# A change to a kernel

A Trainium2 kernel in Tile. Each change is traced through the code before it is run; then its result is given, and at the end why.

## The inputs

From the reference program:

~~~python
D_MODEL = 1024
BATCH = 1
SEQ = 512
DEPTH = 2
LRU_WIDTH = D_MODEL // 2
LRU_BLOCKS = 8
LRU_BLOCK = LRU_WIDTH // LRU_BLOCKS
CONV_WIDTH = 4
LRU_C = 8.0
RET_HEADS = 8
RET_DIM = 64
RET_WIDTH = RET_HEADS * RET_DIM
RET_CHUNK = 128
RET_THETA = 10000.0
AB_IN = 2 * LRU_WIDTH + 4 * RET_WIDTH
AB_OUT = LRU_WIDTH + RET_WIDTH
NSA_HEADS = 16
NSA_KV_GROUPS = 4
NSA_HEAD_DIM = 64
NSA_REP = NSA_HEADS // NSA_KV_GROUPS
KV_WIDTH = NSA_KV_GROUPS * NSA_HEAD_DIM
CMP_LEN = 32
CMP_STRIDE = 16
SLC_LEN = 64
SLC_TOPK = 16
WINDOW = 512
NSA_QBLOCK = 32
ROPE_THETA = 500000.0
ROT_DIM = NSA_HEAD_DIM // 4
NSA_IN = NSA_HEADS * NSA_HEAD_DIM + 6 * KV_WIDTH + 3 * NSA_HEADS
FFN_HIDDEN = ((8 * D_MODEL // 3 + 255) // 256) * 256
EPS = 1e-6
NEG = -1e30
BIG = 1e30
N_EVEN = (DEPTH + 1) // 2
N_ODD = DEPTH // 2
kernel_name = 'hybrid_rglru_retention_nsa'
~~~

The reference program's inputs, by name, type and shape:

~~~text
x: float32 [1, 512, 1024]
attn_norm: float32 [2, 1024]
ab_w_in: float32 [1, 1024, 3072]
conv_w: float32 [1, 4, 512]
conv_b: float32 [1, 512]
gate_a_w: float32 [1, 8, 64, 64]
gate_a_b: float32 [1, 512]
gate_x_w: float32 [1, 8, 64, 64]
gate_x_b: float32 [1, 512]
lru_lambda: float32 [1, 512]
ab_w_out: float32 [1, 1024, 1024]
nsa_w_in: float32 [1, 1024, 2608]
cmp_pe_k: float32 [1, 32, 64]
cmp_k_w1: float32 [1, 2048, 64]
cmp_k_w2: float32 [1, 64, 64]
cmp_pe_v: float32 [1, 32, 64]
cmp_v_w1: float32 [1, 2048, 64]
cmp_v_w2: float32 [1, 64, 64]
nsa_w_out: float32 [1, 1024, 1024]
ffn_norm: float32 [2, 1024]
ffn_w1: float32 [2, 1024, 2816]
ffn_w3: float32 [2, 1024, 2816]
ffn_w2: float32 [2, 2816, 1024]
final_norm: float32 [1024]
~~~

## The kernel

This version passes the check below. Parts that the changes do not touch are left out, as marked.

~~~python
# ... lines 1 to 4 stand in the diff
from concourse import mybir
F32 = mybir.dt.float32
F32R = mybir.dt.float32r
AF = mybir.ActivationFunctionType
ALU = mybir.AluOpType
AX = mybir.AxisListType
PSUM = bass.MemoryType.PSUM
P = 128
D = 1024
S = 512
NT = S // P
KD = D // P
LW = 512
RH = 8
RD = 64
H = 16
G = 4
R = 4
DH = 64
FH = 2816
NH = FH // P
CL = 32
CS = 16
NC = (S - CL) // CS + 1
# ... lines 29 to 35 stand in the diff
        e = ctx.enter_context
        self.const = e(tc.tile_pool(name="const", bufs=1))
# ... lines 38 to 52 stand in the diff
        return self.gr.tile(shape, dt, tag="g2", name=name)
    def s1(self, shape, name, dt=F32):
        return self.sm.tile(shape, dt, tag="sm", name=name)
    def psA(self, name):
        return self.pa.tile([P, 512], F32, tag="a", name=name)
    def psB(self, name):
        return self.pb.tile([P, 512], F32, tag="b", name=name)
    def psC(self, name):
        return self.pc.tile([P, 512], F32, tag="c", name=name)
# ... lines 62 to 99 stand in the diff
        return hi, lo
    def put_hg(self, hg, k, h, gcol):
        nc = self.nc
# ... lines 103 to 108 stand in the diff
        nc = self.nc
        if k == 0:
            nc.scalar.activation(self.acc[:, c], h, AF.Square)
            return
        sq = self.g2([P, S], name="sq")[:, c]
# ... lines 114 to 117 left out
    def stat_r(self, tiles=range(NT), last=None):
        nc = self.nc
        n = len(tiles)
        ps = self.psC("ps_stat")
        for j, part in enumerate([self.acc] if last is None else [self.acc, last]):
            for i, t in enumerate(tiles):
                nc.tensor.matmul(ps[:, i:i + 1], part[:, t * P:(t + 1) * P] if j == 0 else part[:, i * P:(i + 1) * P], self.ones[:, 0:1], start=(j == i == 0),
                                 stop=(i == n - 1 and (j == 1 or last is None)))
        ms = self.s1([P, NT], "ms")[:, 0:n]
        nc.vector.tensor_scalar(ms, ps[:, 0:n], 1.0 / D, EPS, op0=ALU.mult, op1=ALU.add)
        r = self.const.tile([P, NT], F32, tag="rtok", name="rtok", bufs=2)[:, 0:n]
        nc.gpsimd.tensor_tensor(r, ms, self.mhalf[:, 0:n], op=ALU.pow)
        return r
    def stat_bc(self, r):
        n = r.shape[1]
        pb = self.psC("ps_rbc")
# ... lines 134 to 136 left out
    def stat_rb(self, r):
        rb = self.const.tile([P, S], F32, tag="rbc", name="rbc", bufs=1)
        self.nc.scalar.copy(rb, self.stat_bc(r))
        return rb
# ... lines 141 to 144 left out
        self.ones = c.tile([P, 8], F32, name="ones")
# ... lines 146 to 155 left out
        self.gain = [v[:, 8 * i:8 * i + 8] for i in range(5)]
# ... lines 157 to 160 left out
        self.ident = c.tile([P, P], F32, name="ident")
# ... lines 162 to 168 left out
        def take(n):
            nonlocal o
            t = self.tab[:, o:o + n]
            o += n
            return t
# ... lines 174 to 187 left out
    def softplus(self):
        nc = self.nc
        V = nc.vector
# ... lines 191 to 193 left out
        V.tensor_tensor(az, z, self.lam, op=ALU.max)
# ... lines 195 to 197 left out
        V.tensor_scalar(den, ex, 2.0, None, op0=ALU.add)
        V.reciprocal(den, den)
        V.tensor_tensor(s, ex, den, op=ALU.mult)
        V.tensor_tensor(s2, s, s, op=ALU.mult)
        terms = 9
# ... lines 203 to 206 left out
        V.tensor_tensor(acc, acc, s, op=ALU.mult)
        V.tensor_scalar(rel, z, 0.0, None, op0=ALU.max)
        V.scalar_tensor_tensor(acc, acc, 2.0, rel, op0=ALU.mult, op1=ALU.add)
        p4, m8 = t("p4"), t("m8")
        V.tensor_scalar(p4, acc, 4.0, None, op0=ALU.mult)
        V.tensor_scalar(m8, acc, -8.0, None, op0=ALU.mult)
        return p4, m8
# ... lines 214 to 220 stand in the diff
        self.setup()
        hg = self.new_hg()
# ... lines 223 to 246 stand in the diff
                T.matmul(px[m], wl[:, c], HH(k), start=False, stop=False)
                T.matmul(px[m], wh[:, c], HL(k), start=False, stop=(k == KD - 1))
            if k == KD - 2:
                r = self.stat_r()
        rb = self.stat_rb(r)
# ... lines 252 to 256 left out
        for m in range(4):
# ... lines 258 to 263 left out
            for ax, dst, bias in ((0, tt, self.gab), (1, iv, self.gxb)):
                pg = self.psC("ps_gate")
                T.matmul(pg, self.gw[m // 2][:, m % 2, ax, :], c, start=True, stop=True)
                last = A.activation(dst[:, m, :], pg, AF.Sigmoid, bias=bias[:, m:m + 1])
        rdec = {}
        for nm, dec in (("q", self.qdec), ("k", self.kdec)):
            t = self.const.tile([P, NT, RH], F32, name="rdec_" + nm)
# ... lines 271 to 292 stand in the diff
                    b = self.g2([P, S], name="b_qk")
                    bv, ev, dv = (x.rearrange("p (h z d) -> p h z d", z=2, d=32) for x in (b, e, dst[:, t, :]))
                    sn = self.rsin[:, t:t + 1, :].broadcast_to([P, RH, 32])
                    for z in range(2):
                        V.tensor_tensor(bv[:, :, z, :], ev[:, :, 1 - z, :], sn, op=ALU.mult)
                    for z, op in ((0, ALU.subtract), (1, ALU.add)):
                        V.tensor_tensor(dv[:, :, z, :], dv[:, :, z, :], bv[:, :, z, :], op=op)
                yield t
        def lru():
            es = []
            for m in range(4):
# ... lines 304 to 312 left out
                V.tensor_scalar(t, t, -1.0, 1.0, op0=ALU.mult, op1=ALU.add)
                yield
            for m in range(4):
                e, t, u = es[m], tt[:, m, :], iv[:, m, :]
                self.after(A.activation(e, e, AF.Sqrt, scale=-1.0), tanh)
                Q.tensor_tensor(u, u, e, op=ALU.mult)
# ... lines 319 to 339 stand in the diff
            Q.tensor_tensor(y, y, xc[:, m, :], op=ALU.mult)
            A.copy(lruH[:, m, :], y)
            V.tensor_tensor(lruL[:, m, :], y, lruH[:, m, :].bitcast(F32), op=ALU.subtract)
        for _ in project("g"):
            pass
        h = self.h = [self.b8([P, 4, S], name="h") for _ in range(2)]
        for k in range(KD):
            nc.sync.dma_start(h[k // 4][:, k % 4, :], a["xT"][k])
        ret = self.retention_out(oT, tok["g"])
# ... lines 349 to 365 stand in the diff
    def retention_core(self, tok):
        nc = self.nc
        V, A, Q, T = nc.vector, nc.scalar, nc.gpsimd, nc.tensor
        zs = None
        for t in range(NT):
            qt, kt, vt = (tok[n][:, t, :] for n in "qkv")
            tr = {}
            for n, src in (("q", qt), ("k", kt)):
                pt = self.psC("ps_tr")
# ... lines 375 to 379 left out
            for par in range(2):
# ... lines 381 to 384 left out
                sx = self.g2([P, 4, P], name="sT")
# ... lines 386 to 419 left out
    def retention_out(self, o, g):
        nc = self.nc
        V, A, Q, T = nc.vector, nc.scalar, nc.gpsimd, nc.tensor
        retH = self.b8([P, 4, S], F32R, name="retH")
        retL = self.b8([P, 4, S], F32R, name="retL")
        for t in range(NT):
            Q.tensor_tensor(g[:, t, :], g[:, t, :], o[:, t, :], op=ALU.mult)
            pt = self.psC("ps_tr")
            for p in range(4):
                T.transpose(pt[:, p * P:(p + 1) * P], g[:, t, p * P:(p + 1) * P], self.ident)
            p4 = pt.rearrange("p (a b) -> p a b", a=4)
            oh, ol = retH[:, :, t * P:(t + 1) * P], retL[:, :, t * P:(t + 1) * P]
            A.copy(oh, p4)
            V.tensor_tensor(ol, p4, oh.bitcast(F32), op=ALU.subtract)
        return retH, retL
    def after(self, inst, dep):
        self.tc.add_manual_dep(
# ... lines 437 to 506 stand in the diff
                pass
            late = self.final(c, last)
        for _ in late:
            pass
        return hn
    def rope(self, x, n, cos, sin):
        V, Q = self.nc.vector, self.nc.gpsimd
# ... lines 514 to 518 left out
        V.tensor_tensor(c, v, cs, op=ALU.mult)
        V.tensor_tensor(s, v, sn, op=ALU.mult)
# ... lines 521 to 523 left out
        self.nc.scalar.activation(dst, src.unsqueeze(2).broadcast_to(list(dst.shape)), AF.Copy, scale=scale)
    def load_gates(self):
        nc = self.nc
        raw = self.g2([P, KD, 48], name="wg_raw")
# ... lines 528 to 533 left out
    def layer1(self, hg):
        nc, a, tc = self.nc, self.a, self.tc
        V, A, Q, T = nc.vector, nc.scalar, nc.gpsimd, nc.tensor
# ... lines 537 to 539 left out
        A.copy(self.triNeg, self.tneg)
        hdram = self.dram.tile([KD, P, S], F32, name="hdram")
        for k in range(KD):
            nc.sync.dma_start(hdram[k], self.h[k // 4][:, k % 4, :])
        cw = self.b8([P, 2, 16, DH], name="cw1")
# ... lines 545 to 562 stand in the diff
            T.matmul(ps[0:96, :], wg(k), HH(k), start=(k == 0), stop=(k == KD - 1))
            if k < KD - 1:
                T.matmul(ps[0:48, :], wg(k)[:, 0:48], HL(k), start=False, stop=False)
            if k == KD - 2:
# ... lines 567 to 580 stand in the diff
            T.transpose(pt[:, t * 96:(t + 1) * 96], gf[0:96, t * P:(t + 1) * P], self.ident[0:96, 0:96])
        gate = self.const.tile([P, NT, 48], F32, name="gate")
        p4 = pt[:, 0:NT * 96].rearrange("p (t z c) -> p t z c", t=NT, z=2)
        A.copy(gate, p4[:, :, 0])
        V.tensor_tensor(gate, p4[:, :, 1], gate, op=ALU.add)
        for t in range(NT):
            A.activation(gate[:, t, :], gate[:, t, :], AF.Sigmoid, scale=r[:, t:t + 1])
        r8 = self.const.tile([P, NT], F32, name="r8")
        V.tensor_scalar(r8, r, DH ** -0.5, None, op0=ALU.mult)
        T2 = [self.b8([P, G, S], name="t2") for _ in range(2)]
# ... lines 591 to 602 stand in the diff
                self.twice(kv, ps[:, x * G * DH:(x + 1) * G * DH].rearrange("p (g d) -> p g d", g=G), r[:, t:t + 1])
                kvs.append(kv.rearrange("p g z d -> p (g z d)"))
            def turn(t=t, kvs=kvs):
                for x in range(2):
                    pt = self.psC("ps_tr")
                    for g in range(G):
                        T.transpose(pt[:, g * P:(g + 1) * P], kvs[x][:, g * P:(g + 1) * P], self.ident)
                    p4 = pt.rearrange("p (g c) -> p g c", g=G)
# ... lines 611 to 617 stand in the diff
                ps = self.psC("ps_c")
                n = G * NC
                for m in range(16):
                    T.matmul(ps[0:DH, 0:n], cw[:, x, m, :], T2[x][:, :, 2 * m:2 * m + CS * (NC - 1) + 1:CS], start=(m == 0), stop=(m == 15))
                cb = cbias[x]
                hid = self.g2([P, G, 32], name="hid")
                V.memset(hid[0:DH], 0.0)
                A.activation(hid[0:DH, :, 0:NC], ps[0:DH, 0:n].rearrange("p (g n) -> p g n", g=G), AF.Gelu_apprx_tanh, bias=cb[0:DH])
                p2 = self.psC("ps_c2")
                T.matmul(p2[:, 0:DH], hid[0:DH], c2[0:DH, x, 0:DH], start=True, stop=True)
                if x:
                    vc = self.const.tile([P, P], F32R, name="vc")
                    A.copy(vc[:, 0:DH], p2[:, 0:DH])
                    V.tensor_tensor(vc[:, DH:P], p2[:, 0:DH], vc[:, 0:DH].bitcast(F32), op=ALU.subtract)
                    continue
                kc = self.g2([P, 2, DH], name="kc")
                self.twice(kc.unsqueeze(1), p2[:, 0:DH].unsqueeze(1), 1.0)
                self.rope(kc, 2, self.ccos, self.csin)
                pt = self.psC("ps_tr")
                T.transpose(pt[:, 0:P], kc.rearrange("p z d -> p (z d)"), self.ident)
                kc2 = self.const.tile([P, G, 2, 32], F32R, name="kc2")
                p3 = pt[:, 0:P].rearrange("p (g n) -> p g n", g=G)
                A.copy(kc2[:, :, 0], p3)
# ... lines 641 to 653 stand in the diff
                kf = ks.rearrange("p g z d -> p (g z d)")
                vp = ps[:, G * DH:].rearrange("p (g d) -> p g d", g=G)
                vh, vl = vv[:, t, :, 0:DH], vv[:, t, :, DH:P]
                A.activation(vh, vp, AF.Copy, scale=r[:, t:t + 1])
                V.scalar_tensor_tensor(vl, vp, r[:, t:t + 1], vh.bitcast(F32), op0=ALU.mult, op1=ALU.subtract)
                def turn(b=b, t=t, kf=kf):
                    pt = self.psC("ps_tr")
                    for g in range(G):
                        T.transpose(pt[:, g * P:(g + 1) * P], kf[:, g * P:(g + 1) * P], self.ident)
                    p4 = pt.rearrange("p (g c) -> p g c", g=G)
                    for gp in range(2):
# ... lines 665 to 671 stand in the diff
        qlate = self.b8([P, 2, H, DH], name="qlate")
        stacked = set()
        def stack(t, qf, c):
            pt = self.psC("ps_tr")
            for p in range(4):
                T.transpose(pt[:, p * P:(p + 1) * P], qf[:, p * P:(p + 1) * P], self.ident)
            p4 = pt.rearrange("p (g c) -> p g c", g=4)
            for par in range(2):
                hi, lo = (slice(0, DH), slice(DH, P))[::1 - 2 * par]
                hs = QS[t][:, 8 * c + par:8 * c + 8:2, :]
# ... lines 682 to 708 stand in the diff
            self.plan("w1o", u, 2048)
        self.plan_ffn(1)
# ... lines 711 to 726 stand in the diff
    def attention(self, QS, stack, stacked, qlate, halves, KH, KL, VV, kc2, vc, gate, OH, OL, fill):
        nc = self.nc
        V, A, Q, T = nc.vector, nc.scalar, nc.gpsimd, nc.tensor
        cmp_pt = {}
        out_ps = {}
        def compressed(i):
# ... lines 733 to 738 left out
            for half in range(2):
                ps = self.psA("ps_s")
                ph = ps.rearrange("p (r g z n) -> p r g z n", r=R, g=2, z=2)
# ... lines 742 to 804 left out
            u.nm = self.sm.tile([P, 2], F32, tag="nm", name="nm")
# ... lines 806 to 857 left out
        tiles = halves[0] + halves[1]
        units = [make(i, g, bs) for i in tiles for g in range(G) for bs in (((0,), (1,)) if i >= 2 else ((0, 1),))]
# ... lines 860 to 914 left out
        while pend:
            block_v(*pend.pop(0))
        while side:
            advance()
        for i, g in list(out_ps):
# ... lines 920 to 928 stand in the diff
        t0 = c.start // P
        r = self.stat_r(range(t0, t0 + n), last)
        yield
        pb = self.stat_bc(r)
        yield
# ... lines 934 to 939 left out
    def run(self):
        hg = self.layer0()
# ... lines 942 to 946 left out
        hg = self.ffn(0, hg, self.gain[2])
# ... lines 948 to 950 left out
        hg = self.layer1(hg)
        if self.upto == 2:
            return
        self.ffn(1, hg, None, want_hg=False)
# ... lines 955 to 976 left out
    return np.ascontiguousarray(np.concatenate(cols, axis=1).astype(f))
def pack(i):
# ... lines 979 to 997 left out
    fm = lambda w, mk: c(w.reshape(w.shape[0] // P, P, -1, mk, P).transpose(2, 1, 3, 0, 4).reshape(w.shape[1] // P // mk, P, -1))
    tm = lambda w: c(w.reshape(2, 4, P, -1, 512).transpose(3, 0, 2, 1, 4).reshape(-1, P, 2048))
    sec = lambda n: w[:, n * 512:(n + 1) * 512]
    o["w0t"] = tm(np.concatenate([sec(n) for n in (1, 2, 3, 4, 0, 5)], axis=1))
    wo = i["ab_w_out"][0]
# ... lines 1003 to 1011 stand in the diff
    o["w1o"] = fm(i["nsa_w_out"][0], 2)
    o["cw1"] = c(np.stack([i["cmp_%s_w1" % n][0].reshape(16, P, DH).transpose(1, 0, 2) for n in "kv"], axis=1))
    c2 = np.zeros((P, 2, DH + 16), f)
    for x, n in enumerate("kv"):
        c2[:DH, x, :DH] = i["cmp_%s_w2" % n][0]
# ... lines 1017 to 1031 left out
~~~

## The check

Each version is built for the chip and then run in the instruction-level simulator with its race detector on. The run must end, and the outputs must be finite and agree with the reference within bounds. A version can fail by a data race, a semaphore race, a deadlock, NaN or inf, wrong values, a read of memory that it has not written, or a refusal by the build. The simulator fills memory that was never written with NaN and refuses most reads of bytes that still belong to an earlier tile. Tile gives a tile its slot at its first write; tiles of one tag take their slots in the order in which the code first writes them, while other ready work may be reordered; a deadlock over slots is found when the kernel is built.

## Change 1, to the kernel above

~~~diff
--- before.py
+++ after.py
@@ -1,4 +1,5 @@
 from contextlib import ExitStack
+from functools import partial
 import numpy as np
 import concourse.bass as bass
 import concourse.tile as tile
@@ -29,7 +30,17 @@
 ROT = 16
 EPS = 1e-6
 NEG = -1e30
-QUADS = ((0, 4), (4, 4), (8, 3))
+NSET = 6
+BUFS_W = 4
+class Weights:
+    def __init__(self, trunk, n):
+        self.trunk, self.n, self.parts = trunk, n, []
+    def at(self, a, b):
+        i = a // 1024
+        assert (b - 1) // 1024 == i
+        while len(self.parts) <= i:
+            self.parts.append(self.trunk.next_part())
+        return tuple(x[:, a - 1024 * i:b - 1024 * i] for x in self.parts[i])
 class Trunk:
     def __init__(self, ctx, tc, a, out, dbg=None, upto=99):
         self.tc, self.nc, self.a, self.out, self.dbg, self.upto = tc, tc.nc, a, out, dbg or {}, upto
@@ -38,15 +49,16 @@
         self.big = e(tc.tile_pool(name="big", bufs=13))
         self.gr = e(tc.tile_pool(name="gr", bufs=12))
         self.sm = e(tc.tile_pool(name="sm", bufs=12))
-        self.wr = e(tc.tile_pool(name="wr", bufs=2))
-        self.wh = e(tc.tile_pool(name="wh", bufs=3))
-        self.wl = e(tc.tile_pool(name="wl", bufs=3))
+        self.wr = e(tc.tile_pool(name="wr", bufs=BUFS_W))
+        self.wh = e(tc.tile_pool(name="wh", bufs=BUFS_W))
+        self.wl = e(tc.tile_pool(name="wl", bufs=BUFS_W))
         self.pa = e(tc.tile_pool(name="pa", bufs=4, space=PSUM))
         self.pb = e(tc.tile_pool(name="pb", bufs=2, space=PSUM))
         self.pc = e(tc.tile_pool(name="pc", bufs=2, space=PSUM))
         self.dram = e(tc.tile_pool(name="dram", bufs=1, space=bass.MemoryType.DRAM))
-        self.units = []
-        self.ready = []
+        self.sources, self.loaded, self.streams, self.ready = [], [], [], []
+        self.n_loaded = self.n_freed = 0
+        self.ahead = 3
     def b8(self, shape, dt=F32, name="b8"):
         return self.big.tile(shape, dt, tag="b8", name=name)
     def g2(self, shape, dt=F32, name="g2"):
@@ -62,38 +74,107 @@
     def tap(self, name, ap):
         if name in self.dbg:
             self.nc.sync.dma_start(self.dbg[name], ap)
+    def raw(self):
+        return self.wr.tile([P, 2048], F32, tag="wr", name="wr")
+    def pair(self):
+        return tuple(p.tile([P, 1024], F32R, tag=t, name=n) for p, t, n in ((self.wh, "wh", "whi"), (self.wl, "wl", "wlo")))
+    def load(self):
+        while self.sources and self.n_loaded < self.n_freed + BUFS_W:
+            src, n = self.sources.pop(0)
+            w = self.raw()[:, 0:n]
+            self.nc.sync.dma_start(w, src)
+            self.loaded.append(w)
+            self.n_loaded += 1
+    def freed(self):
+        self.n_freed += 1
+        self.load()
+    def take(self):
+        self.load()
+        return self.loaded.pop(0)
+    def split(self, x):
+        n = x.shape[1]
+        hi, lo = (t[:, 0:n] for t in self.pair())
+        k = 2 if n > 512 else 1
+        for i in range(k):
+            c = slice(i * n // k, (i + 1) * n // k)
+            self.nc.scalar.copy(hi[:, c], x[:, c])
+        self.nc.vector.tensor_tensor(lo, x, hi.bitcast(F32), op=ALU.subtract)
+        return hi, lo
     def plan(self, name, idx, n):
-        self.units.append((self.a[name][idx], n))
-    def blank(self):
-        src, n = self.units.pop(0)
-        w = self.wr.tile([P, 2048], F32, tag="wr", name="wr")
-        hi = self.wh.tile([P, 2048], F32R, tag="wh", name="whi")
-        lo = self.wl.tile([P, 2048], F32R, tag="wl", name="wlo")
-        return w[:, 0:n], src, hi, lo
-    def split(self, w, hi, lo, c):
-        self.nc.scalar.copy(hi[:, c], w[:, c])
-        self.nc.vector.tensor_tensor(lo[:, c], w[:, c], hi[:, c].bitcast(F32), op=ALU.subtract)
-    def fetch(self):
-        with self.tc.high_priority(offset=10):
-            w, src, hi, lo = self.blank()
-            self.nc.sync.dma_start(w, src)
-            n, k = w.shape[1], 4
-            for i in range(k):
-                self.split(w, hi, lo, slice(i * n // k, (i + 1) * n // k))
-        self.ready.append((hi, lo))
+        self.sources.append((self.a[name][idx], n))
+        def parts():
+            w = self.take()
+            for c in range(0, n, 1024):
+                yield self.split(w[:, c:min(c + 1024, n)])
+            self.freed()
+        self.streams.append(parts())
+    def plan_set(self, name, idx, n):
+        for j in range(4):
+            self.sources.append((self.a[name][idx + (j,)], n))
+        Q = self.nc.gpsimd
+        def parts():
+            b11, b21 = self.take(), self.take()
+            h = [slice(c, min(c + 1024, n)) for c in range(0, n, 1024)]
+            sub = lambda o, x, y: Q.tensor_tensor(o, x, y, op=ALU.subtract)
+            b12 = None
+            for c in h:
+                yield self.split(b11[:, c])
+                b12 = self.take() if b12 is None else b12
+                sub(b11[:, c], b12[:, c], b11[:, c])
+            b22 = self.take()
+            for c in h:
+                yield self.split(b21[:, c])
+            for c in h:
+                sub(b12[:, c], b22[:, c], b12[:, c])
+            for c in h:
+                yield self.split(b11[:, c])
+                sub(b11[:, c], b22[:, c], b11[:, c])
+            for c in h:
+                yield self.split(b11[:, c])
+                sub(b21[:, c], b21[:, c], b11[:, c])
+            self.freed()
+            for x in (b22, b12, b21):
+                for c in h:
+                    yield self.split(x[:, c])
+                self.freed()
+        self.streams.append(parts())
     def prefetch(self, n):
-        while self.units and len(self.ready) < n:
-            self.fetch()
-    def unit(self, ahead=2):
-        self.prefetch(1 + ahead)
+        while self.streams and len(self.ready) < n:
+            with self.tc.high_priority(offset=10):
+                x = next(self.streams[0], None)
+            if x is None:
+                self.streams.pop(0)
+            else:
+                self.ready.append(x)
+    def next_part(self):
+        self.prefetch(1 + self.ahead)
         return self.ready.pop(0)
-    def mm3(self, ps, terms, first=True, last=True):
-        mm = self.nc.tensor.matmul
+    def unit(self, n=2048):
+        return Weights(self, n)
+    def mm3(self, ps, terms, first=True, last=True, onto=False):
+        mm = partial(self.nc.tensor.matmul, skip_group_check=onto)
         n = len(terms)
         for k, (ah, al, bh, bl) in enumerate(terms):
             mm(ps, ah, bh, start=(first and k == 0), stop=False)
             mm(ps, ah, bl, start=False, stop=False)
             mm(ps, al, bh, start=False, stop=(last and k == n - 1))
+    def stream_t(self, HH, HL, name="ps_t"):
+        w = [self.unit(), self.unit()]
+        ps = [self.psA(name) for _ in range(4)]
+        for i in range(4):
+            for t in range(4):
+                c = slice(t * P, (t + 1) * P)
+                terms = []
+                for k in (2 * i, 2 * i + 1):
+                    wk = w[k // 4].at(k % 4 * S, (k % 4 + 1) * S)
+                    if name == "ps_y":
+                        terms.append((wk[0][:, c], wk[1][:, c], HH(k), HL(k)))
+                    else:
+                        terms.append((HH(k)[:, c], HL(k)[:, c], wk[0], wk[1]))
+                self.mm3(ps[t], terms, i == 0, i == 3)
+                if i == 3:
+                    yield t, ps[t]
+                yield 4 * i + t, None
     def new_hg(self):
         hi = [self.b8([P, 4, S], F32R, name="hgh") for _ in range(2)]
         lo = [self.b8([P, 4, S], F32R, name="hgl") for _ in range(2)]
@@ -103,6 +184,75 @@
         hi, lo = hg[0][k // 4][:, k % 4, :], hg[1][k // 4][:, k % 4, :]
         nc.scalar.activation(hi, h, AF.Copy, scale=gcol)
         nc.vector.scalar_tensor_tensor(lo, h, gcol, hi.bitcast(F32), op0=ALU.mult, op1=ALU.subtract)
+    def new_sg(self):
+        t = lambda *n: self.b8([P, *n], F32R, name="sg")
+        return t(2, 4, 256), [t(4, 2, 256) for _ in range(2)], [[t(2, 4, 256) for _ in range(2)] for _ in range(2)]
+    def sg_at(self, sg, n, p, c):
+        i = int(n[-1])
+        if n == "A11":
+            return tuple(sg[0][:, z, p, c] for z in range(2))
+        if n[0] == "A":
+            return tuple(sg[1][z][:, p, 0 if n == "A12" else 1, c] for z in range(2))
+        return tuple(sg[2][z][p // 2][:, p % 2, i - 1, c] for z in range(2))
+    def put_sg(self, sg, k, h, gain):
+        V, A = self.nc.vector, self.nc.scalar
+        x = self.g2([P, 2, 256], name="xg")
+        A.activation(x.rearrange("p t s -> p (t s)"), h, AF.Copy, scale=gain[:, k:k + 1])
+        p = k // 2
+        def put(hi, lo, v):
+            A.copy(hi, v)
+            V.tensor_tensor(lo, v, hi.bitcast(F32), op=ALU.subtract)
+        if k % 2 == 0:
+            self.even = x
+            put(*(sg[0][:, z, p, :] for z in range(2)), x[:, 0])
+            return
+        x, y = self.even, x
+        put(*(sg[1][z][:, p] for z in range(2)), y)
+        u, v = (self.g2([P, 2, 256], name="sx") for _ in range(2))
+        V.tensor_tensor(u[:, 0], x[:, 1], y[:, 1], op=ALU.add)
+        V.tensor_tensor(u[:, 1], u[:, 0], x[:, 0], op=ALU.subtract)
+        V.tensor_tensor(v[:, 0], x[:, 0], x[:, 1], op=ALU.subtract)
+        V.tensor_tensor(v[:, 1], y[:, 0], u[:, 1], op=ALU.subtract)
+        for i, w in ((0, u), (2, v)):
+            put(*(sg[2][z][p // 2][:, p % 2, i:i + 2] for z in range(2)), w)
+    def strassen(self, sg, n, after, last):
+        nc = self.nc
+        V, A = nc.vector, nc.scalar
+        w = self.unit(7 * 4 * n)
+        ps = {}
+        rest = {}
+        def keep(b, name, i, r):
+            c = rest[name, i] = self.g2([P, S], name="part")[:, 0:n]
+            A.activation(c, ps[b, i][:, 0:n], AF.Copy, scale=r())
+        def add(b, name, i, r):
+            c = rest.pop((name, i))
+            V.scalar_tensor_tensor(c, ps[b, i][:, 0:n], r(), c, op0=ALU.mult, op1=ALU.add)
+            after(name, i, c)
+        R = lambda t: (lambda: self.rtok[:, t:t + 1])
+        for j, (b, op) in enumerate((("X", "A11"), ("Y", "A12"), ("V", "S1"), ("X", "S2"), ("V", "S4"), ("X", "S3"), ("Z", "A22"))):
+            last(j)
+            if j == 1:
+                for i in range(2):
+                    keep("X", "11", i, R(i))
+            first = j in (0, 1, 2, 6)
+            for i in range(2):
+                if first:
+                    ps[b, i] = self.psA("ps_" + b) if b in "XV" else self.psB("ps_" + b)
+                o = ps[b, i][:, 0:n]
+                self.mm3(o, [self.sg_at(sg, op, p, slice(i * P, (i + 1) * P)) + w.at((j * 4 + p) * n, (j * 4 + p + 1) * n) for p in range(4)], first, True, j in (3, 4, 5))
+                if j == 1:
+                    add("Y", "11", i, R(i))
+                elif j == 2:
+                    keep("V", "22", i, R(2 + i))
+                elif j == 3:
+                    keep("X", "12", i, R(i))
+                elif j == 4:
+                    add("V", "12", i, R(i))
+                elif j == 5:
+                    keep("X", "21", i, R(2 + i))
+                    add("X", "22", i, R(2 + i))
+                elif j == 6:
+                    add("Z", "21", i, R(2 + i))
     def stat_start(self):
         self.acc = self.const.tile([P, S], F32, tag="acc", name="acc", bufs=1)
     def stat_add(self, k, h, c=slice(0, S), last_apart=False):
@@ -214,7 +364,7 @@
     def layer0(self):
         nc, a = self.nc, self.a
         V, A, Q, T = nc.vector, nc.scalar, nc.gpsimd, nc.tensor
-        for u in range(12):
+        for u in range(2, 12):
             self.plan("w0t", u, 2048)
         for u in range(4):
             self.plan("w0o", u, 2048)
@@ -223,24 +373,26 @@
         HH = lambda k: hg[0][k // 4][:, k % 4, :]
         HL = lambda k: hg[1][k // 4][:, k % 4, :]
         xin = [self.b8([P, 4, S], name="xin") for _ in range(2)]
-        wx = [self.blank() for _ in range(2)]
+        raws = [self.raw() for _ in range(2)]
+        wx = [self.pair() for _ in range(4)]
         self.stat_start()
         for k in range(KD):
             x = xin[k // 4][:, k % 4, :]
-            w, src, hi, lo = wx[k // 4]
             c = slice((k % 4) * S, (k % 4 + 1) * S)
-            nc.sync.dma_start(w[:, c], src[:, c])
+            w = raws[k // 4][:, c]
+            hi, lo = (t[:, (k % 2) * S:(k % 2 + 1) * S] for t in wx[k // 2])
+            nc.sync.dma_start(w, a["w0t"][k // 4][:, c])
             nc.sync.dma_start(x, a["xT"][k])
-            nc.scalar.copy(hi[:, c], w[:, c])
+            nc.scalar.copy(hi, w)
             self.put_hg(hg, k, x, self.gain[0][:, k:k + 1])
-            nc.vector.tensor_tensor(lo[:, c], w[:, c], hi[:, c].bitcast(F32), op=ALU.subtract)
+            nc.vector.tensor_tensor(lo, w, hi.bitcast(F32), op=ALU.subtract)
         for k in range(KD):
             self.stat_add(k, xin[k // 4][:, k % 4, :])
-        wx = [tuple(v.rearrange("p (k c) -> p k c", k=4) for v in u[2:]) for u in wx]
+        self.n_loaded, self.n_freed = 2, 2
         self.setup2()
         px = [self.psA("ps_x") for _ in range(3)] + [self.psB("ps_x")]
         for k in range(KD):
-            wh, wl = (w[:, k % 4, :] for w in wx[k // 4])
+            wh, wl = (w[:, (k % 2) * S:(k % 2 + 1) * S] for w in wx[k // 2])
             for m in range(4):
                 c = slice(m * P, (m + 1) * P)
                 T.matmul(px[m], wh[:, c], HH(k), start=(k == 0), stop=False)
@@ -271,22 +423,21 @@
             V.tensor_tensor(t, dec, r.unsqueeze(2).broadcast_to([P, NT, RH]), op=ALU.mult)
             rdec[nm] = t
         tok = {}
-        def units():
-            return [tuple(x.rearrange("p (k c) -> p k c", k=4) for x in self.unit()) for _ in range(2)]
         def project(nm):
             dst = tok[nm] = self.b8([P, NT, S], name="tok_" + nm)
-            w = units()
-            for t in range(NT):
-                ps = self.psA("ps_t")
-                tc_ = slice(t * P, (t + 1) * P)
-                self.mm3(ps, [(HH(k)[:, tc_], HL(k)[:, tc_], w[k // 4][0][:, k % 4, :], w[k // 4][1][:, k % 4, :]) for k in range(KD)])
+            turns = []
+            for t, ps in self.stream_t(HH, HL):
+                if ps is None:
+                    yield t
+                    continue
                 if nm == "v":
                     A.activation(dst[:, t, :], ps, AF.Copy, scale=r[:, t:t + 1])
                 elif nm == "g":
                     A.activation(dst[:, t, :], ps, AF.Silu, scale=r[:, t:t + 1])
                 else:
                     e = self.g2([P, S], name="e_qk")
-                    V.tensor_tensor(e.rearrange("p (h d) -> p h d", h=RH), ps.rearrange("p (h d) -> p h d", h=RH), rdec[nm][:, t, :].unsqueeze(2).broadcast_to([P, RH, RD]), op=ALU.mult)
+                    with self.tc.high_priority(offset=60):
+                        V.tensor_tensor(e.rearrange("p (h d) -> p h d", h=RH), ps.rearrange("p (h d) -> p h d", h=RH), rdec[nm][:, t, :].unsqueeze(2).broadcast_to([P, RH, RD]), op=ALU.mult)
                     e4 = e.rearrange("p (x d) -> p x d", d=32)
                     d4 = dst[:, t, :].rearrange("p (x d) -> p x d", d=32)
                     Q.tensor_tensor(d4, e4, self.rcos[:, t:t + 1, :].broadcast_to([P, 2 * RH, 32]), op=ALU.mult)
@@ -319,21 +470,18 @@
                 V.tensor_tensor_scan(xc[:, m, :], t, u, 0.0, op0=ALU.mult, op1=ALU.add)
                 yield
         steps = lru()
-        plan = [0, 2, 2, 2, 2]
         for nm in "qkv":
             for t in project(nm):
-                for _ in range(plan.pop(0) if plan else 0):
+                if t % 2:
                     next(steps, 0)
         for _ in steps:
             pass
         oT = self.retention_core(tok)
         lruH = self.b8([P, 4, S], F32R, name="lruH")
         lruL = self.b8([P, 4, S], F32R, name="lruL")
-        w = units()
-        for m in range(4):
-            c = slice(m * P, (m + 1) * P)
-            ps = self.psA("ps_y")
-            self.mm3(ps, [(w[k // 4][0][:, k % 4, c], w[k // 4][1][:, k % 4, c], HH(k), HL(k)) for k in range(KD)])
+        for m, ps in self.stream_t(HH, HL, "ps_y"):
+            if ps is None:
+                continue
             y = self.g2([P, S], name="y")
             V.tensor_tensor(y, ps, rb, op=ALU.mult)
             A.activation(y, y, AF.Gelu_apprx_tanh)
@@ -349,17 +497,17 @@
         hg = None
         for half, (oh, ol) in enumerate(((lruH, lruL), ret)):
             if half:
-                hg = self.new_hg()
+                hg = self.new_sg()
                 self.stat_start()
             for m in range(8):
                 if m % 4 == 0:
-                    wh, wl = (w.rearrange("p (m k c) -> p m k c", m=4, k=4) for w in self.unit())
+                    w = self.unit()
                 ps = self.psA("ps_f")
-                self.mm3(ps, [(wh[:, m % 4, k, :], wl[:, m % 4, k, :], oh[:, k, :], ol[:, k, :]) for k in range(4)])
+                self.mm3(ps, [w.at((m % 4 * 4 + k) * P, (m % 4 * 4 + k + 1) * P) + (oh[:, k, :], ol[:, k, :]) for k in range(4)])
                 hm = h[m // 4][:, m % 4, :]
                 V.tensor_tensor(hm, ps, hm, op=ALU.add)
                 if half:
-                    self.put_hg(hg, m, hm, self.gain[1][:, m:m + 1])
+                    self.put_sg(hg, m, hm, self.gain[1])
                     self.stat_add(m, hm)
         self.tap("h0", h[0])
         return hg
@@ -437,70 +585,106 @@
             getattr(inst, "ins", inst), getattr(dep, "ins", dep).name,
             mybir.DependencyInfo(mybir.DependencyClass.NoSync, mybir.DependencyReason.DATA), reason="table order")
     def plan_ffn(self, layer):
-        for half in range(2):
-            for j in range(11):
-                self.plan("wff%d" % layer, half * 11 + j, 2048)
-            for m in range(8):
-                self.plan("w2_%d" % layer, half * 8 + m, 11 * P)
-    def ffn(self, layer, hg, gain_next, want_hg=True):
+        for ph in range(3):
+            for j in range(2):
+                if 2 * ph + j < 5:
+                    self.plan_set("wff%d" % layer, (2 * ph + j,), 2048)
+                else:
+                    self.plan_set("wfg%d" % layer, (), 1024)
+            for mg in range(2):
+                if ph < 2:
+                    for j in range(2):
+                        self.plan("w2a%d" % layer, 4 * ph + 2 * mg + j, 2048)
+                else:
+                    self.plan("w2a%d" % layer, 8 + mg, 2048)
+                    self.plan("w2b%d" % layer, mg, 1024)
+    def ffn(self, layer, sg, gain_next, want_hg=True):
         nc = self.nc
         V, A, Q, T = nc.vector, nc.scalar, nc.gpsimd, nc.tensor
-        HH = lambda k: hg[0][k // 4][:, k % 4, :]
-        HL = lambda k: hg[1][k // 4][:, k % 4, :]
         h = self.h
-        r = rb = None
+        self.rtok = None
         hn = None
-        for half in range(2):
-            gh = [None] * 11
-            gl = [None] * 11
-            for q0, n in QUADS:
-                ghq = self.b8([P, 4, S], F32R, name="gh")
-                glq = self.b8([P, 4, S], F32R, name="gl")
-                for j in range(q0, q0 + n):
-                    wh, wl = (w.rearrange("p (u k c) -> p u k c", u=2, k=KD) for w in self.unit())
-                    pu, pv = self.psA("ps_u"), self.psA("ps_v")
-                    for ps, u in ((pu, 0), (pv, 1)):
-                        self.mm3(ps, [(wh[:, u, k, :], wl[:, u, k, :], HH(k), HL(k)) for k in range(KD)])
-                        if r is None:
-                            r = self.stat_r()
-                    if rb is None:
-                        rb = self.stat_rb(r)
-                    s = self.g2([P, S], name="s")
-                    V.tensor_tensor(s, pu, rb, op=ALU.mult)
-                    A.activation(s, s, AF.Silu)
-                    v = self.g2([P, S], name="v")
-                    V.tensor_tensor(v, pv, rb, op=ALU.mult)
-                    Q.tensor_tensor(v, v, s, op=ALU.mult)
-                    gh[j], gl[j] = ghq[:, j - q0, :], glq[:, j - q0, :]
-                    A.copy(gh[j], v)
-                    V.tensor_tensor(gl[j], v, gh[j].bitcast(F32), op=ALU.subtract)
-            if half and want_hg:
+        later = []
+        def flush(j):
+            while later and later[0][0] <= j:
+                later.pop(0)[1]()
+        for ph in range(3):
+            gs = []
+            for q in range(2):
+                n = S if 2 * ph + q < 5 else S // 2
+                nj = n // P
+                g = [self.b8([P, 4, S], F32R, name="g" + x) for x in "hl"]
+                gs.append((g, nj))
+                vals = {}
+                def turn(t, v, g=g, nj=nj):
+                    pt = self.psC("ps_tr")
+                    for j in range(nj):
+                        T.transpose(pt[:, j * P:(j + 1) * P], v[:, j * P:(j + 1) * P], self.ident)
+                    p4 = pt[:, 0:nj * P].rearrange("p (j c) -> p j c", j=nj)
+                    hi, lo = (x[:, 0:nj, t * P:(t + 1) * P] for x in g)
+                    A.copy(hi, p4)
+                    V.tensor_tensor(lo, p4, hi.bitcast(F32), op=ALU.subtract)
+                def after(name, i, c):
+                    if name[1] == "2":
+                        A.activation(c, c, AF.Silu)
+                    t = 2 * (name[0] == "2") + i
+                    if t not in vals:
+                        vals[t] = c
+                        return
+                    u = vals.pop(t)
+                    Q.tensor_tensor(c, c, u, op=ALU.mult)
+                    later.append(((6 if t < 2 else 8), lambda: turn(t, c)))
+                def before(j):
+                    if j == 1 and self.rtok is None:
+                        self.rtok = self.stat_r()
+                    flush(j)
+                flush(7)
+                later[:] = [(j - 7, f) for j, f in later]
+                self.strassen(sg, n, after, before)
+            if ph == 2 and want_hg:
                 self.load_gates()
                 hn = self.new_hg()
-            if half:
+            if ph == 2:
                 self.stat_start()
             tail = []
-            for m in range(8):
-                wh, wl = (w[:, 0:11 * P].rearrange("p (j c) -> p j c", j=11) for w in self.unit())
+            def part(ps, w, q, m, first, last, c=slice(0, S)):
+                (gh, gl), nj = gs[q]
+                self.mm3(ps, [w.at((m % 4 * nj + j) * P, (m % 4 * nj + j + 1) * P) + (gh[:, j, c], gl[:, j, c]) for j in range(nj)], first, last)
+            def done(m, ps):
                 hm = h[m // 4][:, m % 4, :]
-                if half and not want_hg and m >= 6:
-                    tail.append((m, wh, wl, hm))
-                    continue
-                ps = self.psB("ps_2")
-                self.mm3(ps, [(wh[:, j, :], wl[:, j, :], gh[j], gl[j]) for j in range(11)])
                 V.tensor_tensor(hm, ps, hm, op=ALU.add)
-                if half:
+                if ph == 2:
                     if want_hg:
                         self.put_hg(hn, m, hm, gain_next[:, m:m + 1])
                     self.stat_add(m, hm)
+            flush(7)
+            w = [self.unit(2048), self.unit(gs[1][1] * 512)]
+            ps = [self.psA("ps_2") for _ in range(4)]
+            for m in range(4):
+                part(ps[m], w[0], 0, m, True, False)
+                if m == 2:
+                    flush(99)
+            for m in range(4):
+                part(ps[m], w[1], 1, m, False, True)
+                done(m, ps[m])
+            w = [self.unit(2048), self.unit(gs[1][1] * 512)]
+            for m in range(4, 8):
+                if ph == 2 and not want_hg and m >= 6:
+                    tail.append((m, h[m // 4][:, m % 4, :]))
+                    continue
+                p2 = self.psA("ps_2")
+                part(p2, w[0], 0, m, True, False)
+                part(p2, w[1], 1, m, False, True)
+                done(m, p2)
         late = iter(())
         for c in (slice(0, S // 2), slice(S // 2, S)) if tail else ():
-            for m, wh, wl, hm in tail:
+            for m, hm in tail:
                 ps = self.psB("ps_2")[:, c]
-                for j in range(11):
-                    self.mm3(ps, [(wh[:, j, :], wl[:, j, :], gh[j][:, c], gl[j][:, c])], j == 0, j == 10)
-                    if (m, j) in ((6, 4), (6, 9), (7, 0)):
-                        next(late, 0)
+                part(ps, w[0], 0, m, True, False, c)
+                next(late, 0)
+                part(ps, w[1], 1, m, False, True, c)
+                if m == 6:
+                    next(late, 0)
                 V.tensor_tensor(hm[:, c], ps, hm[:, c], op=ALU.add)
                 last = self.stat_add(m, hm[:, c], c, True)
             for _ in late:
@@ -545,18 +729,21 @@
         nc.gpsimd.dma_start(cw, a["cw1"])
         c2 = self.const.tile([P, 2, DH + 16], F32, name="cw2")
         nc.gpsimd.dma_start(c2, a["cw2"])
-        def pe_bias(x):
+        def pe_weights(x):
             t = self.b8([P, 16, DH], name="pew")
             Q.tensor_tensor(t, cw[:, x], c2[:, x, DH:DH + 16].unsqueeze(2).broadcast_to([P, 16, DH]), op=ALU.mult)
             w = self.g2([P, DH], name="pes")
             V.tensor_reduce(w, t.rearrange("p m d -> p d m"), axis=AX.X, op=ALU.add)
+            return w
+        def pe_bias(x):
             pb = self.psC("ps_cb")
-            T.matmul(pb[0:DH, 0:1], w, self.ones[:, 0:1], start=True, stop=True)
+            T.matmul(pb[0:DH, 0:1], pes[x], self.ones[:, 0:1], start=True, stop=True)
             cb = self.s1([P, 1], "cb")
             A.copy(cb[0:DH], pb[0:DH, 0:1])
             return cb
         HH = lambda k: hg[0][k // 4][:, k % 4, :]
         HL = lambda k: hg[1][k // 4][:, k % 4, :]
+        pes = [pe_weights(x) for x in range(2)]
         wg = lambda k: self.wg[k // 4][:, k % 4, :]
         ps = self.psA("ps_g")
         for k in range(KD):
@@ -567,14 +754,9 @@
                 T.matmul(ps[0:48, :], wg(KD - 1)[:, 0:48], HL(KD - 1), start=False, stop=False)
         gf = self.g2([P, S], name="gf")
         A.copy(gf[0:96, :], ps[0:96, :])
-        def proj(t, w):
-            c = slice(t * P, (t + 1) * P)
-            ps = self.psA("ps_t")
-            self.mm3(ps, [(HH(k)[:, c], HL(k)[:, c], w[k // 4][0][:, k % 4, :], w[k // 4][1][:, k % 4, :]) for k in range(KD)])
-            return ps
-        units = lambda: [tuple(x.rearrange("p (k c) -> p k c", k=4) for x in self.unit()) for _ in range(2)]
-        w = units()
-        ahead = proj(0, w)
+        first = self.stream_t(HH, HL)
+        for _ in range(4):
+            next(first)
         r = self.stat_r()
         pt = self.psC("ps_tr")
         for t in range(NT):
@@ -591,12 +773,16 @@
         KH, KL = ([self.b8([P, 2, 2, S], F32R, name="k" + n) for _ in range(2)] for n in "hl")
         VV = []
         deferred = []
-        def flush():
-            while deferred:
-                deferred.pop(0)()
-        for t in range(NT):
-            ps = proj(t, w) if t else ahead
-            flush()
+        now = 0
+        def flush(lag=3):
+            nonlocal now
+            now += 1
+            while deferred and deferred[0][0] <= now - lag:
+                deferred.pop(0)[1]()
+        for t, ps in first:
+            if ps is None:
+                flush()
+                continue
             kvs = []
             for x in range(2):
                 kv = self.g2([P, G, 2, DH], name="kv")
@@ -611,7 +797,7 @@
                     (A.copy if x else V.tensor_copy)(T2[x][0:DH, :, t * P:(t + 1) * P], p4[0:DH])
                     s0 = 1 if t == 0 else 0
                     A.copy(T2[x][DH:P, :, t * P + s0 - 1:(t + 1) * P - 1], p4[DH:P, :, s0:])
-            deferred.append(turn)
+            deferred.append((now, turn))
         def compress():
             cbias = [pe_bias(x) for x in range(2)]
             for x in range(2):
@@ -641,13 +827,13 @@
                 V.tensor_tensor(kc2[:, :, 1], p3, kc2[:, :, 0].bitcast(F32), op=ALU.subtract)
             return kc2, vc
         for b in range(2):
-            w = units()
             vv = self.b8([P, NT, G, P], F32R, name="vv")
-            for t in range(NT):
-                ps = proj(t, w)
-                flush()
-                if b == t == 0:
-                    kc2, vc = compress()
+            for t, ps in self.stream_t(HH, HL):
+                if ps is None:
+                    flush()
+                    if b == 0 and t == 9:
+                        kc2, vc = compress()
+                    continue
                 ks = self.g2([P, G, 2, DH], name="ks")
                 self.twice(ks, ps[:, 0:G * DH].rearrange("p (g d) -> p g d", g=G), r[:, t:t + 1])
                 self.rope(ks.rearrange("p g z d -> p (g z) d"), 2 * G, self.pcos[:, t, :], self.psin[:, t, :])
@@ -665,7 +851,7 @@
                         dh, dl = (x[gp][:, b, :, t * P:(t + 1) * P] for x in (KH, KL))
                         A.copy(dh, p4[:, 2 * gp:2 * gp + 2])
                         V.tensor_tensor(dl, p4[:, 2 * gp:2 * gp + 2], dh.bitcast(F32), op=ALU.subtract)
-                deferred.append(turn)
+                deferred.append((now, turn))
             VV.append(vv)
         halves = ((2, 3), (1, 0))
         QS = {t: self.b8([P, H, P], F32R, name="qs") for t in halves[0]}
@@ -682,27 +868,34 @@
                 A.copy(hs[hi], p4[hi])
                 V.tensor_tensor(hs[lo], p4[hi], hs[hi].bitcast(F32), op=ALU.subtract)
             stacked.add((t, c))
-        def queries(c, w, ts):
+        def by_tile(w, ts):
             for t in ts:
                 ps = self.psA("ps_t")
                 cc = slice(t * P, (t + 1) * P)
-                terms = [(HH(k)[:, cc], HL(k)[:, cc], w[k // 4][0][:, k % 4, :], w[k // 4][1][:, k % 4, :]) for k in range(KD)]
                 for k0 in range(0, KD, 2):
-                    self.mm3(ps, terms[k0:k0 + 2], k0 == 0, k0 == KD - 2)
+                    self.mm3(ps, [(HH(k)[:, cc], HL(k)[:, cc]) + w[k // 4].at(k % 4 * S, (k % 4 + 1) * S) for k in (k0, k0 + 1)], k0 == 0, k0 == KD - 2)
+                    yield t, None
+                flush(0)
+                yield t, ps
+        def queries(c, tiles):
+            for t, ps in tiles:
+                if ps is None:
+                    if c == 0:
+                        flush()
                     yield
-                flush()
+                    continue
                 late = t in halves[1]
                 qt = qlate[:, halves[1].index(t), 8 * c:8 * c + 8, :] if late else self.g2([P, 8, DH], name="qt")
                 A.activation(qt, ps.rearrange("p (h d) -> p h d", h=8), AF.Copy, scale=r8[:, t:t + 1])
                 self.rope(qt, 8, self.pcos[:, t, :], self.psin[:, t, :])
                 if not late:
-                    deferred.append(lambda t=t, qt=qt: stack(t, qt.rearrange("p h d -> p (h d)"), c))
+                    deferred.append((now, lambda t=t, qt=qt: stack(t, qt.rearrange("p h d -> p (h d)"), c)))
                 yield
-            flush()
-        for _ in queries(0, units(), halves[0] + halves[1]):
+            if c:
+                flush(0)
+        for _ in queries(0, self.stream_t(HH, HL)):
             pass
-        w = units()
-        fill = queries(1, w, halves[0] + halves[1])
+        fill = queries(1, by_tile([self.unit(), self.unit()], halves[0] + halves[1]))
         OH, OL = ([self.b8([P, 4, S], F32R, name="o" + n) for _ in range(2)] for n in "hl")
         self.attention(QS, stack, stacked, qlate, halves, KH, KL, VV, kc2, vc, gate, OH, OL, fill)
         for u in range(4):
@@ -711,16 +904,16 @@
         h = self.h = [self.b8([P, 4, S], name="h") for _ in range(2)]
         for k in range(KD):
             nc.sync.dma_start(h[k // 4][:, k % 4, :], hdram[k])
-        hn = self.new_hg()
+        hn = self.new_sg()
         self.stat_start()
         for m in range(KD):
             if m % 2 == 0:
-                wh, wl = (w.rearrange("p (m k c) -> p m k c", m=2, k=8) for w in self.unit(ahead=2))
+                w = self.unit()
             ps = self.psA("ps_p")
-            self.mm3(ps, [(wh[:, m % 2, k, :], wl[:, m % 2, k, :], OH[k // 4][:, k % 4, :], OL[k // 4][:, k % 4, :]) for k in range(8)])
+            self.mm3(ps, [w.at((m % 2 * 8 + k) * P, (m % 2 * 8 + k + 1) * P) + (OH[k // 4][:, k % 4, :], OL[k // 4][:, k % 4, :]) for k in range(8)])
             hm = h[m // 4][:, m % 4, :]
             V.tensor_tensor(hm, ps, hm, op=ALU.add)
-            self.put_hg(hn, m, hm, self.gain[3][:, m:m + 1])
+            self.put_sg(hn, m, hm, self.gain[3])
             self.stat_add(m, hm)
         self.tap("h2", h[0])
         return hn
@@ -920,9 +1113,7 @@
             for _ in finish(i, g):
                 pass
     def probs(self):
-        n = self.nprob = getattr(self, "nprob", -1) + 1
-        pool, tag = ((self.wr, "wr"), (self.wh, "wh"), (self.wr, "wr"), (self.wl, "wl"))[n % 4]
-        return pool.tile([P, 2048], F32, tag=tag, name="prob")
+        return self.wr.tile([P, 2048], F32, tag="wr", name="prob")
     def final(self, c, last):
         nc = self.nc
         n = (c.stop - c.start) // P
@@ -1003,9 +1194,13 @@
     o["w0o"] = c(np.concatenate([fm(wo[:LW], 4), fm(wo[LW:], 4)]))
     for l in range(2):
         a, b, w2 = i["ffn_w1"][l], i["ffn_w3"][l], i["ffn_w2"][l]
-        ab = np.stack([a, b]).reshape(2, KD, P, NH, P)
-        o["wff%d" % l] = c(ab.transpose(3, 2, 0, 1, 4).reshape(NH, P, 2048))
-        o["w2_%d" % l] = c(w2.reshape(2, 11, P, 8, P).transpose(0, 3, 2, 1, 4).reshape(16, P, 11 * P))
+        blocks = lambda c: np.stack([v.reshape(4, 2, P, -1)[:, z, :, c].transpose(1, 0, 2).reshape(P, -1) for v, z in ((b, 0), (b, 1), (a, 0), (a, 1))])
+        o["wff%d" % l] = c(np.stack([blocks(slice(512 * q, 512 * q + 512)) for q in range(5)]))
+        o["wfg%d" % l] = c(blocks(slice(2560, FH)))
+        t2 = w2.reshape(NH, P, 2, 4, P)
+        w2u = lambda j0, nj, mg: t2[j0:j0 + nj, :, mg].transpose(1, 2, 0, 3).reshape(P, -1)
+        o["w2a%d" % l] = c(np.stack([w2u(8 * ph + 4 * q, 4, mg) for ph in range(2) for mg in range(2) for q in range(2)] + [w2u(16, 4, mg) for mg in range(2)]))
+        o["w2b%d" % l] = c(np.stack([w2u(20, 2, mg) for mg in range(2)]))
     w = i["nsa_w_in"][0]
     o["w1t"] = tm(np.concatenate([w[:, 1024:2560].reshape(D, 3, 512).reshape(D, -1), w[:, :1024]], axis=1))
     o["w1g"] = c(w[:, 2560:].reshape(KD, P, 48).transpose(1, 0, 2).reshape(P, -1))
~~~

### Trace

1. Hunks, in diff order.
 - `Weights`, `NSET`, `BUFS_W`: weights become lazy parts of 1024 columns, taken from one global list.
 - Pools: `wr` 2 to 4 slots, `wh` and `wl` from 3 of 2048 to 4 of 1024 columns.
 - `load`/`take`/`split`/`plan`/`plan_set`/`prefetch`/`next_part`: streaming through tags `wr`, `wh`, `wl`.
 - `mm3` with `onto`, `stream_t`: k-outer accumulation in four `psA` banks.
 - `new_sg`, `put_sg`, `strassen`: seven-product FFN on seven `b8` tiles, with `psA` and `psB` accumulators.
 - `layer0`: `wx` as four pairs, `project` on `stream_t`, `lru` pacing, output projection on `w.at`.
 - `plan_ffn`, `ffn`: three phases of two groups, deferred transposes in `later`, new w2 loops.
 - `layer1`: lagged `deferred`, `pe_weights`, `by_tile`.
 - `probs` only on `wr`. Host packing `wff`, `wfg`, `w2a`, `w2b`.

2. Space. Per partition, before: 2*8 + 3*8 + 3*8 = 64 KiB. After: 4*8 + 4*4 + 4*4 = 64 KiB. There is no growth.

3. Part slots. `prefetch(1 + self.ahead)` holds four ready parts, and one is popped. In `stream_t`, i=0 uses part 0 of unit 0 for all four t, i=1 part 1, i=2 part 0 of unit 1, i=3 the last. Asking for the next part creates a fifth tile whose slot is that of a part whose readers are already emitted. The order of requests equals the stream order here. In `layer0`, `self.n_loaded, self.n_freed = 2, 2` matches the two hand-made raws, whose splits are emitted before.

4. Does `plan_set` starve on `wr`? It takes four raws and `load` admits `n_freed + BUFS_W`. The previous stream reaches its `self.freed()` when resumed to exhaustion, before the next generator starts, so all four can load. `probs` shares `wr`, but during attention only the last query units remain and their splits do not depend on probabilities; the w1o plans come afterwards. No cycle shows.

5. Is the seven-product algebra right? `put_sg` makes S1 = A21+A22, S2 = S1-A11, S3 = A11-A21, S4 = A12-S2. The stream yields b11, b21, T1 = b12-b11, T2 = b22-T1, b22, b22-b12, b21-T2, in the same order as the operands A11, A12, S1, S2, S4, S3, A22. X after j=3 is P1+P6. V after j=4 is S1T1+S4b22, so block 12 is their sum. Block 22 is the kept P5 plus X after j=5, and block 21 is X plus A22(b21-T2). All are the expected blocks. The host stacks w3 as columns 1 and w1 as columns 2, and `name[1] == "2"` receives Silu, which agrees.

6. Accumulating after a read: j=3 uses start False on X. The Trainium skill's PSUM page says a matmul without `first_mm` adds where the bit is set, and only TensorE changes bits. X has its own bank and j=0 set the bits, so the add is right. `psA` holds X and V (4), `psB` holds Y then Z (2).

7. `b8` slots in the FFN: sg 1+2+4 = 7, h 2, g 4, total 13 of 13. `new_hg` in phase 2 is first written in `done`, after the last `strassen`, so sg can be released. In layer 0's second half: lruH, lruL, ret 2, h 2, sg 7 = 13. This fits.

8. Who writes all of `g`? `turn(t, v, g=g, nj=nj)` writes columns t*128 to t*128+127 of its hi and lo tiles. Its calls are deferred: `later.append(((6 if t < 2 else 8), lambda: turn(t, c))`. Here `t` and `c` are locals of `after`, but `turn` is a variable of `ffn`, looked up when the lambda runs. Are lambdas of q=0 run after `turn` is rebound?
 - q=0: block 12 finishes at j=4 for t=0,1, key 6. `before(6)` runs them with q=0's `turn`, which is correct.
 - Block 21 finishes at j=6 for t=2,3, key 8. Nothing at q=0 reaches 8.
 - q=1: `g` is new, `def turn` rebinds the cell. `flush(7)` pops nothing, the keys become 1, and `before(1)` runs both lambdas. They call q=1's `turn`, whose default `g` is q=1's pair.
 Thus q=0's t=2,3 data goes to columns 256..511 of q=1's tiles. q=1's own t=2,3 lambdas overwrite them at `flush(99)`.

9. Does any other line write columns 256..511 of q=0's pair? Only `turn` writes g. After the rebind nothing holds q=0's `turn`. The default arguments `g=g, nj=nj` bind tiles per function, not which function the lambda names. So half of each q=0 tile stays unwritten.

10. Is it read? `part(ps[m], w[0], 0, m, True, False)` at m=0 uses `gh[:, j, c]` with `c=slice(0, S)`, so the moving operand is 512 columns, including 256..511. Those bytes lie in a reused `b8` slot (all 13 are used by layer 0), so they still belong to an earlier tile, or are NaN fill if untouched. This happens in `ffn(0)`, phase 0, on every schedule.

11. The w2 loops. For m 0..3 all of `w[0]` is used before `w[1]`, in stream order. For m=4..7 they interleave: m=4 takes part #0 for `w[0]`, then `w[1].at(0, ...)` calls `next_part` and gets #1. The plan puts #1 as the second half of unit q=0 (m 6,7); q=1's first half is #2. At m=6 `w[0]` gets #2. So m=4,5, and one term of m=6,7, multiply the wrong weights: finite wrong values, certain too, but emitted after step 10's read. Slots: #4 waits for #0, whose last reader at m=5 needs only #0 and #1, so there is no deadlock.

12. Rest of layer 1. `by_tile` keeps four parts over all tiles and has no fifth to load. The `deferred` lambdas capture `t=t, qt=qt`, and the layer-1 `turn` is stored as an object, not by name, so the fault of step 8 does not recur there.

13. Ranking. The unwritten half of the q=0 `g` tiles is read at m=0 of phase 0, certain on every schedule. The swapped w2 parts come later. The forecast is a refused read of bytes that the current tile never wrote, with wrong values behind it.

Verdict before the run: it reads memory that it has not written, or goes out of bounds (chance of passing: 2 in 100).

### Result

The version read memory that it had not written, or went out of bounds.

~~~text
RuntimeError: Attempt to read data for sbuf tensor gh_1829 (id: 232) accessed memory that's potentially conflicting with
  - lruL_1158 (line 63, 
~~~

## Trying a fix

Steps 8 to 10 found it: gh_1829 is a high `g` tile whose unwritten columns still hold lruL_1158; the message is cut there. Binding `turn` in each `after` supplies the right tile. Step 11's swapped parts are mended too: both parts of `w[0]` are requested before `w[1]`.

~~~diff
--- before.py
+++ after.py
@@ -625,5 +625,5 @@
                     A.copy(hi, p4)
                     V.tensor_tensor(lo, p4, hi.bitcast(F32), op=ALU.subtract)
-                def after(name, i, c):
+                def after(name, i, c, turn=turn):
                     if name[1] == "2":
                         A.activation(c, c, AF.Silu)
@@ -669,12 +669,15 @@
                 done(m, ps[m])
             w = [self.unit(2048), self.unit(gs[1][1] * 512)]
+            ps = {}
             for m in range(4, 8):
                 if ph == 2 and not want_hg and m >= 6:
                     tail.append((m, h[m // 4][:, m % 4, :]))
                     continue
-                p2 = self.psA("ps_2")
-                part(p2, w[0], 0, m, True, False)
-                part(p2, w[1], 1, m, False, True)
-                done(m, p2)
+                ps[m] = self.psA("ps_2")
+                part(ps[m], w[0], 0, m, True, False)
+            w[0].at(2047, 2048)
+            for m in ps:
+                part(ps[m], w[1], 1, m, False, True)
+                done(m, ps[m])
         late = iter(())
         for c in (slice(0, S // 2), slice(S // 2, S)) if tail else ():
~~~

Each deferred transpose now writes its own group's pair, so all 512 columns exist before the w2 loops read them. The second loop holds at most four `psA` tiles, as the first does, and takes its parts in planned order; the tail takes three parts, the last of the stream. No pool grows. The remaining risk is a later fault in layer 1 or in slot order that the first one hid; passing is more likely than not. Chance of passing: 70 in 100.

The patched version passed the check.

The pass bears out that the `turn=turn` binding ends the refused read: the other hunk changes no write of a `g` tile. The w2 order of step 11 was mended in the same try, so neither hunk is proven alone, and the patched version was not run on a chip. The patch cures both faults and keeps the deferral. It gives up one interleaving: in the loop over m=4..7 every q=0 term is now issued before any q=1 term, so `done(4, ...)` comes later in the code.

The try's "the tail takes three parts" is wrong. That loop has taken all three before the tail begins, and the tail reads two of them: the second part of `w[0]` and the only part of `w[1]`.

## Why change 1 failed

By the code, a closure resolves a name when it is called, so `lambda: turn(t, c)` follows a later `def turn`; a default argument on `after` fixes the function at its definition. Before the change nothing was queued: the loop wrote `gh[j]` and `gl[j]` directly. A chip would be harmed (not run): no instruction writes the missing columns, so the matmul would use stale bytes.

The trace in hindsight. The forecast before the run was right. Step 8 decided it, and steps 9 and 10 followed it to the read.

Step 11 errs in part: "So m=4,5, and one term of m=6,7". In phases 0 and 1, m=4,5 have one wrong term, q=1's (part #1 for #2); their q=0 term with #0 is right. In phase 2, m=6,7 have both terms wrong: #2 for #1 and #1 for #2.

That second fault follows from the code, but no run showed it: the first run stopped before it, and the patched version asks for both parts of `w[0]` before `w[1]`, as planned.

Step 12's "has no fifth to load" rests on left-out plan lines.

To carry over. When a loop queues lambdas for a later pass and redefines a helper each pass, check which names each lambda resolves when run: default arguments in the helper do not fix which helper the lambda calls.
